# A change to a kernel

A Trainium2 kernel in raw Bass. Each change is traced through the code before it is run; then its result is given, and at the end why.

## The inputs

From the reference program:

~~~python
D_MODEL = 1024
BATCH = 1
SEQ = 512
DEPTH = 2
D_FF = 2816
MLA_HEADS = 4
MLA_NOPE_DIM = 64
MLA_ROPE_DIM = 32
MLA_V_DIM = 64
MLA_Q_LORA = 256
MLA_KV_LORA = 128
DIFF_HEADS = 4
DIFF_QK_DIM = 32
DIFF_V_DIM = 64
NSA_HEADS = 8
NSA_GROUPS = 2
NSA_DK = 64
NSA_DV = 64
CMP_BLOCK = 32
CMP_STRIDE = 16
CMP_HIDDEN = 256
SEL_BLOCK = 64
SEL_TOPK = 16
WINDOW = 512
NSA_Q_BLOCK = 64
ATTN_Q_BLOCK = 128
ROPE_THETA = 10000.0
EPS = 1e-6
NEG = -1e30
FORCE = 1e4
D_MIX = MLA_HEADS * MLA_V_DIM + DIFF_HEADS * DIFF_V_DIM + NSA_HEADS * NSA_DV
IN_SPLITS = (
    MLA_Q_LORA,
    MLA_KV_LORA,
    MLA_ROPE_DIM,
    DIFF_HEADS * 2 * DIFF_QK_DIM,
    DIFF_HEADS * 2 * DIFF_QK_DIM,
    DIFF_HEADS * DIFF_V_DIM,
    NSA_HEADS * NSA_DK,
    3 * 2 * NSA_GROUPS * NSA_DK,
    NSA_HEADS * 3,
)
N_IN = sum(IN_SPLITS)
DEPTH_2 = 1
GRID_W = 64
CTX_LEN = 256
RET_HEADS = 4
RET_DK = 128
RET_DV = 128
RET_CHUNK = 128
GLA_HEADS = 4
GLA_DK = 64
GLA_DV = 128
GLA_RANK = 16
GLA_TAU = 16.0
def setup_inputs(seed=0):
    out = dict(first_inputs(seed))
    for name, value in second_inputs(seed + 1).items():
        if name != "x":
            out[name + "_2"] = value
    return out
def setup_inputs(seed=0):
    import zlib
    import numpy as np
    out = dict(_drawn_inputs(seed))
    spreads = {}
    factors = {'ffn_norm_g': 3.142,
     'mix_norm_g': 2.919,
     'mla_q_norm_g': 8.0,
     'mla_kv_norm_g': 8.0,
     'diff_norm_g': 5.53,
     'nsa_cmp_pos': 8.0,
     'nsa_cmp_b1': 8.0,
     'nsa_gate_b': 8.0,
     'norm1_w_2': 6.953,
     'norm2_w_2': 2.717,
     'ret_norm_w_2': 8.0,
     'gla_norm_w_2': 7.958,
     'norm3_w_2': 7.591}
    for name, (base, spread) in spreads.items():
        noise = np.random.default_rng([zlib.crc32(name.encode()), seed]).standard_normal(out[name].shape)
        drawn = base * np.exp(spread * noise) if base else spread * noise
        out[name] = jnp.asarray(drawn.astype(out[name].dtype))
    for name, factor in factors.items():
        out[name] = (out[name] * factor).astype(out[name].dtype)
    return out
~~~

## The kernel

This version passes the check below. Parts that the changes do not touch are left out, as marked.

~~~python
from contextlib import ExitStack
import numpy as np
import concourse.bass as bass
from concourse import mybir
F32 = mybir.dt.float32
F32R = mybir.dt.float32r
BF16 = mybir.dt.bfloat16
ALU = mybir.AluOpType
ACT = mybir.ActivationFunctionType
AX_X = mybir.AxisListType.X
P = 128
D = 1024
KD = D // P
T = 512
TT = T // P
C = 256
TC = T + C
DEPTH = 2
D_FF = 2816
NF = D_FF // P
# ... lines 21 to 25 left out
MLA_H, MLA_NOPE, MLA_ROPE = 4, 64, 32
MLA_QK = MLA_NOPE + MLA_ROPE
MLA_QR, MLA_KVR = 256, 128
DIFF_H, DIFF_QK = 4, 32
NSA_H, NSA_G = 8, 2
DV = 64
CMP_BLOCK, CMP_STRIDE, CMP_HID = 32, 16, 256
NC = (T - CMP_BLOCK) // CMP_STRIDE + 1
# ... lines 34 to 40 left out
TILES = ([("cq", IN_CQ, 0), ("cq", IN_CQ + P, 1), ("cq", IN_CKV, 2), ("kr", IN_KR, 0), ("ck", CMP_K, 0), ("cv", CMP_V, 0)]
# ... lines 42 to 44 left out
ROW_K = 2
# ... lines 46 to 52 left out
N_MOD = 9
ADA_SLOTS = N_MOD * KD // DEPTH
# ... lines 55 to 57 left out
PAIR_TAPS = CMP_BLOCK // 2
AUX_PAIRS, AUX_RING = 2, 4
AUX_V = PAIR_TAPS // AUX_PAIRS
# ... lines 61 to 77 stand in the diff
PAIRS = GLA_H // 2
GRID_W = 64
TCT = C // P
IN_2 = dict(zip(("rq", "rk", "rv", "rg", "gq", "gk", "gv", "gg", "gates"),
                (int(v) for v in np.cumsum((0, 512, 512, 512, 512, 256, 256, 512, 512 + 2 * GLA_RANK - P)))))
IN_2.update(rk_ctx=IN_2["rk"], gk_ctx=IN_2["gk"])
GATE_ROW = P - 2 * GLA_RANK
SLOTS_2 = []
for _kind, _slots in (("rk", 4), ("rq", 4), ("rk_ctx", 4), ("rv", 4), ("gk", 2), ("gq", 2), ("gk_ctx", 2), ("gv", 4),
                      ("gates", 2), ("rg", 4), ("gg", 4)):
# ... lines 88 to 93 left out
for _s, (_kind, _j, _k0, _nk, _n) in enumerate(SLOTS_2):
    if _k0 + _nk < KD:
        continue
    if _kind in ("rv", "gv"):
        OUTS_2 += [(_s, _kind, 0, _t, _t) for _t in range(TT)]
    if _kind in ("rv", "gv", "rk_ctx", "gk_ctx"):
# ... lines 100 to 125 left out
    def __init__(self, sem, per_layer, start=0):
        self.sem, self.per_layer, self.start = sem, per_layer, start
    def __call__(self, layer, n):
        return self.sem, layer * self.per_layer + (self.start + n)
def build(nc, a, out):
    ctx = ExitStack()
    with ctx:
        top = [(nc.sbuf_base + 63) // 64 * 64]
        def put(name, shape, dt=F32):
            t = nc.alloc_sbuf_tensor_at(name, shape, dt, offset=top[0])
            size = int(np.prod(shape[1:])) * (2 if dt == BF16 else 4)
            top[0] += (size + 31) // 32 * 32
            assert top[0] <= nc.sbuf_usable_end, (name, top[0])
            return t
        def sem(name):
            return ctx.enter_context(nc.semaphore(name))
        def signal(name, per_layer, start=0):
            return Signal(sem(name), per_layer, start)
# ... lines 144 to 148 left out
        h_hi = put("h_hi", [P, KD, T], F32R)
        h_lo = put("h_lo", [P, KD, T], F32R)
        squares_at = top[0]
# ... lines 152 to 157 stand in the diff
        gains = put("gains", [P, 70])
        layer_gains = put("layer_gains", [P, 31])
# ... lines 160 to 165 left out
        ident_b = put("ident_b", [P, P], BF16)
        causal_b = put("causal_b", [P, P], BF16)
# ... lines 168 to 172 left out
        mod = put("mod", [P, 2, N_MOD * KD])
        cond_sum = put("cond_sum", [P, 2])
        decay = put("decay", [P, 2, RET_H])
        top[0] = h_at + (top[0] - h_at + 511) // 512 * 512
        zone = top[0]
# ... lines 178 to 184 left out
        top[0] = zone
# ... lines 186 to 191 left out
        top[0] = zone
# ... lines 193 to 196 left out
        top[0] = zone
        y_rows = put("y_rows", [P, 2, D])
        top[0] = zone
# ... lines 200 to 206 left out
        q_nsa = put("q_nsa", [P, 4, T])
# ... lines 208 to 214 left out
        v_cmp = put("v_cmp", [P, 2, 4 * DV])
        swap = put("swap", [P, P])
        lam_rows = put("lam_rows", [P, 4 * DIFF_QK])
        lam_stats = put("lam_stats", [P, 8])
        diff_gain = put("diff_gain", [P, DV])
        gate_bias = put("gate_bias", [P, 3 * NSA_H])
        gates = put("gates", [P, TT, 3 * NSA_H])
        pos_rows = put("pos_rows", [2 * CMP_BLOCK, P])
        pos_cols = put("pos_cols", [P, 2 * CMP_BLOCK])
        cmp_w2 = put("cmp_w2", [P, 2, 2, DV])
# ... lines 225 to 233 stand in the diff
        latents = put("latents", [P, 3, T])
        latents_hi = put("latents_hi", [P, 3, T], F32R)
        latents_lo = put("latents_lo", [P, 3, T], F32R)
        tok_cmp = nc.alloc_sbuf_tensor_at("tok_cmp", [P, 2, T], F32, offset=zone + 4 * 2 * MLA_H * T)
        top[0] = zone + 4 * (2 * MLA_H * T + TT * MLA_H * DV + 2 * 2 * T + TT * 2 * P + 4 * T + 2 * T + 2 * TT * P)
# ... lines 239 to 250 stand in the diff
        res = put("res", [P, 3, KD, 2])
# ... lines 252 to 259 left out
        top[0] = zone
# ... lines 261 to 276 left out
        def over(name, shape, at, dt=F32):
            return nc.alloc_sbuf_tensor_at(name, shape, dt, offset=at)
        cond = over("cond", [P, KD, COND_M], (nc.sbuf_usable_end - 4 * KD * COND_M) // 32 * 32)
        ada_raw = over("ada_raw", [P, ADA_RING, ADA_K * 2 * P], squares_at)
# ... lines 281 to 304 left out
        psum = ctx.enter_context(nc.psum_tensor("psum", [P, 8, 512], F32))
# ... lines 306 to 324 left out
        scaled = signal("scaled", 4 * NF)
# ... lines 326 to 333 left out
        aux_used = signal("aux_used", 2 * AUX_V + ADA_SLOTS, AUX_RING)
# ... lines 335 to 359 left out
        cmp_kv_done = signal("cmp_kv_done", 1)
# ... lines 361 to 377 stand in the diff
        cmp_pt_ready = signal("cmp_pt_ready", TT)
        cmp_o_done = signal("cmp_o_done", TT)
        cmp_o_ready = signal("cmp_o_ready", TT)
# ... lines 381 to 385 left out
        o_lo_ready = signal("o_lo_ready", 2 * TT)
# ... lines 387 to 474 left out
        def key_values(kind, h, m):
            if kind == "mla":
                return (lambda i: q_mla[0:MLA_QK, h, i]), (lambda n: k_mla[0:MLA_QK, h, 0:n]), (lambda b: v_mla[:, b, h * DV:(h + 1) * DV])
            if kind == "diff":
                r, c = 32 * ((2 * h + m) % 4), (2 * h + m) // 4
                return (lambda i: q_diff[r:r + 32, c, i]), (lambda n: k_diff[r:r + 32, c, 0:n]), (lambda b: v_diff[:, b, h * DV:(h + 1) * DV])
            g, c = h // 4, h % 4
            k, v = (k_slc, v_slc) if kind == "slc" else (k_win, v_win)
            r = DV * g
            return (lambda i: q_nsa[r:r + DV, c, i]), (lambda n: k[r:r + DV, 0:n]), (lambda b: v[:, b, r:r + DV])
        def ada_loaded(layer, n):
# ... lines 486 to 493 stand in the diff
            sp.dma_start(ident[:], a["c_ident"]).then_inc(x_rows_loaded, 16)
# ... lines 495 to 524 left out
            def ffn(layer, s, gate, up, down, done=0):
                for f0, nf in PARTS:
                    turn, _ = slot_of(layer, s)
# ... lines 528 to 530 left out
                    turn, _ = slot_of(layer, s)
# ... lines 532 to 666 left out
        def _(act):
# ... lines 668 to 754 left out
            def mixer_projections(layer):
# ... lines 756 to 850 left out
                for t in range(TT):
# ... lines 852 to 857 left out
                    nc.scalar.activation(v_slc[:, t, :], bank[:, 2 * P:3 * P], ACT.Copy)
                    copy(v_win[:, t, :], bank[:, 3 * P:4 * P])
                next_split(PROJ_SLOTS - 1)
# ... lines 861 to 894 stand in the diff
                    turn, pos = slot_of(layer, OUT_S0 + SLOTS + c)
# ... lines 896 to 900 left out
            rows = [(x_lat, 0, T)]
# ... lines 902 to 904 left out
            nc.scalar.activation(cond[:, :, 0:2], gains_2[:, ROW_COND:ROW_COND + 2 * KD].rearrange("p (g c) -> p c g", g=2), ACT.Silu).then_inc(cond_ready, 1)
# ... lines 906 to 1083 left out
        def _(dve):
# ... lines 1085 to 1214 left out
            def mixer_projections(layer):
# ... lines 1216 to 1233 left out
                def block_taps(v):
# ... lines 1235 to 1239 left out
                    def place(g, odd, x):
                        rows = slice(DV * odd, DV * (odd + 1))
                        for b in range(CMP_BLOCK // CMP_STRIDE):
                            half = CMP_STRIDE // 2
# ... lines 1244 to 1253 left out
                    place(1, 1, tok_cmp[:, v, :]).then_inc(taps_ready.sem, 1)
                nc.vector.memset(v_cmp[:], 0.0)
# ... lines 1256 to 1262 stand in the diff
                dve.wait_ge(*lam_step(layer, 2))
                nc.vector.tensor_scalar(diff_gain[:], diff_gain[:], lam_layer[:, 1:2], None, ALU.mult).then_inc(lam_step.sem, 1)
                dve.wait_ge(*pos_turned(layer, 1))
                nc.vector.tensor_copy(pos_cols[:], psum[:, 7, 0:2 * CMP_BLOCK]).then_inc(pos_ready.sem, 1)
                root_kv = squares[:, 0, 0:T]
                for n, root in enumerate((rstd[:, 0:T], root_kv)):
                    dve.wait_ge(*latent_std(layer, n + 1))
                    nc.vector.reciprocal(root, root).then_inc(turn_read.sem, 1)
# ... lines 1271 to 1307 left out
                nc.vector.tensor_scalar(gates[:], gates[:], 1.0, None, ALU.add).then_inc(gate_step.sem, 1)
                dve.wait_ge(*gate_step(layer, 1))
                nc.vector.reciprocal(gates[:], gates[:]).then_inc(gate_step.sem, 1)
            def cmp_softmax(layer, i):
                n = 2 + 7 * i
# ... lines 1313 to 1323 stand in the diff
                nc.vector.tensor_reduce(cmp_stats[:, 0, :], scores, AX_X, ALU.max).then_inc(cmp_step.sem, 1)
                dve.wait_ge(*cmp_step(layer, n + 2))
                nc.vector.tensor_tensor(scores, scores, wide(cmp_stats[:, 0, :]), ALU.subtract).then_inc(cmp_step.sem, 1)
            def cmp_sums(layer, i):
                n = 2 + 7 * i
                dve.wait_ge(*cmp_exp(layer, i + 1))
                nc.vector.tensor_reduce(cmp_stats[:, 1, :], cmp_p[:, :, 0:NC], AX_X, ALU.add).then_inc(cmp_step.sem, 1)
                dve.wait_ge(*cmp_step(layer, n + 4))
                nc.vector.reciprocal(cmp_stats[:, 1, :], cmp_stats[:, 1, :]).then_inc(cmp_step.sem, 1)
                dve.wait_ge(*cmp_step(layer, n + 5))
                nc.vector.tensor_tensor(cmp_stats[:, 2, :], cmp_stats[:, 1, :],
                                        gates[:, i, :].rearrange("p (h b) -> p h b", b=3)[:, :, 0], ALU.mult).then_inc(cmp_step.sem, 1)
# ... lines 1336 to 1360 stand in the diff
                else:
                    dve.wait_ge(*diff_std(layer, i + 1))
                    nc.vector.reciprocal(diff_stats[:], diff_stats[:]).then_inc(diff_step.sem, 1)
                    dve.wait_ge(*diff_step(layer, 4 * i + 3))
                    nc.vector.tensor_tensor(o, o, wide(diff_stats[:]), ALU.mult).then_inc(diff_step.sem, 1)
                    dve.wait_ge(*diff_step(layer, 4 * i + 4))
                    nc.vector.tensor_tensor(o, o, diff_gain[:].rearrange("p (o d) -> p o d", o=1).broadcast_to([P, DIFF_H, DV]),
                                            ALU.mult).then_inc(diff_ready.sem, 1)
            def turn_o(layer, i):
# ... lines 1370 to 1444 stand in the diff
                for c in range(KD):
                    turn, pos = slot_of(layer, OUT_S0 + c)
                    dve.wait_ge(slot_used, turn * SLOTS + (SLOTS + pos + 1))
                    nc.vector.tensor_tensor(x_lat[:, c, :], psum[:, 6 + c % 2, :], x_lat[:, c, :], ALU.add).then_inc(x_updated.sem, 1)
# ... lines 1449 to 1660 left out
        def _(pe):
# ... lines 1662 to 1747 left out
            def mixer_projections(layer):
# ... lines 1749 to 1871 left out
                for q in range(N_R):
                    weights(ROW_S0 + q)
                    pos = (ROW_S0 + q) % SLOTS
                    for t in range(TT):
# ... lines 1876 to 1880 left out
                            last.then_inc(slot_used, 1)
# ... lines 1882 to 1893 stand in the diff
                pe.wait_ge(*roped(layer, EVENTS - 5))
# ... lines 1895 to 1965 stand in the diff
                    if c >= 2:
# ... lines 1967 to 2193 left out
    rows = np.arange(P) % (dim // 2)
# ... lines 2195 to 2217 left out
        second = i >= middle
# ... lines 2219 to 2269 left out
~~~

## The check

Each version is built for the chip and then run in the instruction-level simulator with its race detector on. The run must end, and the outputs must be finite and agree with the reference within bounds. A version can fail by a data race, a semaphore race, a deadlock, NaN or inf, wrong values, a read of memory that it has not written, or a refusal by the build. The simulator fills memory that was never written with NaN and refuses most reads of bytes that still belong to an earlier tile.

## Change 1, to the kernel above

~~~diff
--- before.py
+++ after.py
@@ -61,17 +61,43 @@
 KEYS_AT, VALUES_AT = 7, 12
 AUX_AT = {at + i: range(v * AUX_V + 2 * i, v * AUX_V + 2 * i + 2) for v, at in enumerate((KEYS_AT, VALUES_AT)) for i in range(AUX_V // 2)}
 PARAMS = 9
-HEADS = ([("mla", h, 0) for h in range(MLA_H)] + [("diff", h, m) for h in range(DIFF_H) for m in range(2)]
-         + [("slc", h, 0) for h in range(NSA_H)] + [("win", h, 0) for h in range(NSA_H)])
-NH = len(HEADS)
-ATT = NH * TT
-SCALED = 2 * DIFF_H // 2 + 2 * NSA_H
-ADA_AT = {6 * i + 1: i for i in range(ADA_SLOTS // 2)}
+GROUPS = ([("mla", 0, [(h, 0) for h in range(MLA_H)])]
+          + [("diff", h0, [(h0 + j, m) for j in range(2) for m in range(2)]) for h0 in (0, 2)]
+          + [(kind, c0, [(4 * g + c0 + j, 0) for j in range(2) for g in range(NSA_G)]) for c0 in (0, 2) for kind in ("slc", "win")])
+NG = len(GROUPS)
+UN = 2 * NG
+NU = UN * TT
+MAPS = 2 * NU
+ADA_STEPS = [UN * i + at for i, steps in enumerate(((5, 12), (2, 6, 9, 13), (2, 5, 8, 10, 13), (1, 3, 5, 7, 9, 11, 13))) for at in steps]
+ADA_AT = {t: n for n, t in enumerate(ADA_STEPS)}
 ADA_K = KD // 2
 ADA_RING = 3
 COND_M = 32
-assert max(ADA_AT) + 3 < ATT and ADA_SLOTS % ADA_RING == 0 and ADA_K * COND_M == P
-AT_TURN, AT_CMP, AT_DIFF = 3, 6, 14
+assert len(ADA_AT) == ADA_SLOTS // 2 and max(ADA_AT) + 1 < NU + 3 and ADA_SLOTS % ADA_RING == 0 and ADA_K * COND_M == P
+AT_CMP, AT_CMP_EXP, AT_TURN, AT_CMP_TURN, AT_CMP_O, AT_DIFF = 1, 3, 5, 6, 8, 10
+SCORE_ORDER, TURN_ORDER = [], []
+for _t in range(NU + 2):
+    _i, _s = divmod(_t, UN)
+    if _t < NU:
+        SCORE_ORDER.append(("unit", _t))
+        if _s == AT_CMP:
+            SCORE_ORDER.append(("cmp", _i))
+    if _t >= 2:
+        TURN_ORDER.append(("unit", _t - 2))
+    if _t < NU:
+        for _at, _kind, _of in ((AT_TURN, "o", _i - 1), (AT_CMP_TURN, "cmp", _i), (AT_CMP_O, "cmp_o", _i)):
+            if _s == _at and _of >= 0:
+                TURN_ORDER.append((_kind, _of))
+TURN_ORDER.append(("o", TT - 1))
+SCORE_AT = {item: n for n, item in enumerate(SCORE_ORDER)}
+TURN_AT = {item: n for n, item in enumerate(TURN_ORDER)}
+def copy_on_dve(u):
+    return u % 4 == 3
+def copies_until(u):
+    return sum(copy_on_dve(n) == copy_on_dve(u) for n in range(u + 1))
+INV_STEPS = {"mla": 1, "diff": 3, "slc": 3, "win": 3}
+def inv_before(w):
+    return sum(INV_STEPS[GROUPS[n % NG][0]] for n in range(w))
 MIX_Y = KD
 RET_H, RET_DK = 4, 128
 GLA_H, GLA_DK, GLA_RANK, GLA_TAU = 4, 64, 16, 16.0
@@ -152,6 +178,7 @@
         squares = put("squares", [P, 2, TC])
         normed_at = top[0]
         normed = put("normed", [P, 2, TC])
+        rstd_at = top[0]
         rstd = put("rstd", [P, TC])
         ident = put("ident", [P, P])
         ones = put("ones", [P, P])
@@ -225,9 +252,9 @@
         cmp_mask = put("cmp_mask", [P, TT, NC])
         cmp_hid = put("cmp_hid", [P, 2, 2, 2, NC])
         k_cmp = put("k_cmp", [P, NC])
-        neg_max = put("neg_max", [P, ATT])
-        exp_sum = put("exp_sum", [P, ATT])
-        scaled_inv = put("scaled_inv", [P, ATT])
+        neg_max = put("neg_max", [P, MAPS])
+        exp_sum = put("exp_sum", [P, MAPS])
+        scaled_inv = put("scaled_inv", [P, MAPS])
         cmp_stats = put("cmp_stats", [P, 3, NSA_H])
         diff_stats = put("diff_stats", [P, DIFF_H])
         latents_at = top[0]
@@ -239,12 +266,17 @@
         cmp_p = put("cmp_p", [P, NSA_H, CMP_BLOCK])
         cmp_pt = put("cmp_pt", [P, 2, P])
         diff_sq = put("diff_sq", [P, DIFF_H, DV])
+        o_first = put("o_first", [P, 2, D // 2])
+        weighted = put("weighted", [P, 4, DV])
+        assert top[0] <= zone + 4 * (2 * MLA_H * T + TT * MLA_H * DV + 2 * 2 * T + TT * 2 * P + 4 * T + 2 * T + 2 * TT * P + 2 * CMP_BLOCK * CMP_BLOCK // 2 + 2 * T)
         top[0] = latents_at
-        probs = put("probs", [P, 2, T])
-        probs_t = put("probs_t", [P, 2, T])
-        o_rows = put("o_rows", [P, 2, D])
-        diff_half = put("diff_half", [P, DV])
-        mod_rows = put("mod_rows", [P, 2 * P])
+        probs = put("probs", [P, 2, 2, T])
+        probs_t = put("probs_t", [P, 2, 2, T])
+        o_nsa_0 = put("o_nsa_0", [P, D // 2])
+        lam_products = put("lam_products", [P, 2 * DIFF_QK])
+        o_nsa_1 = nc.alloc_sbuf_tensor_at("o_nsa_1", [P, D // 2], F32, offset=rstd_at)
+        mod_rows = nc.alloc_sbuf_tensor_at("mod_rows", [P, 2 * P], F32, offset=rstd_at + 4 * D // 2)
+        o_nsa = (o_nsa_0, o_nsa_1)
         top[0] = rope_at
         grid = put("grid", [P, 2, T])
         mod_gain = put("mod_gain", [P, 3, KD, 2])
@@ -361,17 +393,17 @@
         cmp_kv_ready = signal("cmp_kv_ready", 1)
         gate_exp = signal("gate_exp", 1)
         gate_step = signal("gate_step", 2)
-        scores_done = signal("scores_done", ATT)
-        max_ready = signal("max_ready", ATT)
-        exp_ready = signal("exp_ready", ATT)
-        probs_turned = signal("probs_turned", ATT)
-        probs_t_act = signal("probs_t_act", ATT // 2)
-        probs_t_dve = signal("probs_t_dve", ATT // 2)
-        o_done = signal("o_done", ATT)
-        inv_ready = signal("inv_ready", ATT)
-        scaled_ready = signal("scaled_ready", SCALED * TT)
-        o_ready = signal("o_ready", ATT)
-        cmp_scores_done = signal("cmp_scores_done", TT)
+        scores_done = signal("scores_done", NU + TT)
+        max_ready = signal("max_ready", NU)
+        exp_ready = signal("exp_ready", NU)
+        probs_turned = signal("probs_turned", NU)
+        probs_t_act = signal("probs_t_act", sum(not copy_on_dve(u) for u in range(NU)))
+        probs_t_dve = signal("probs_t_dve", sum(copy_on_dve(u) for u in range(NU)))
+        o_done = signal("o_done", NU)
+        inv_ready = signal("inv_ready", inv_before(TT * NG))
+        o_ready = signal("o_ready", TT * NG)
+        ada_read = signal("ada_read", ADA_SLOTS)
+        ada_turned = signal("ada_turned", ADA_SLOTS // 2)
         cmp_step = signal("cmp_step", 7 * TT + 2)
         cmp_exp = signal("cmp_exp", TT)
         cmp_turned = signal("cmp_turned", TT)
@@ -486,8 +518,25 @@
             return aux_loaded[n % ADA_RING](layer, (2 * AUX_V // AUX_RING + n // ADA_RING + 1) * 16)
         def ada_used(layer, n):
             return aux_used(layer, 2 * AUX_V + n)
-        def last_turned(layer, t):
-            return (probs_t_act, probs_t_dve)[t % 2](layer, t // 2 + 1)
+        def probs_copied(layer, u):
+            return (probs_t_dve if copy_on_dve(u) else probs_t_act)(layer, copies_until(u))
+        def scores_read(layer, n):
+            kind, of = SCORE_ORDER[n]
+            return exp_ready(layer, of + 1) if kind == "unit" else cmp_step(layer, 2 + 7 * of + 1)
+        def turn_read_out(layer, n):
+            kind, of = TURN_ORDER[n]
+            if kind == "unit":
+                return probs_copied(layer, of)
+            return {"o": o_lo_ready(layer, 2 * of + 2), "cmp": cmp_pt_ready(layer, of + 1), "cmp_o": cmp_o_ready(layer, of + 1)}[kind]
+        def score_banks(item):
+            return 2 * (SCORE_AT[item] % 2)
+        def unit_maps(u):
+            kind, _, maps = GROUPS[u % UN // 2]
+            return [(kind, *maps[2 * (u % 2) + m]) for m in range(2)]
+        def o_bank():
+            return psum[:, 6, 0:4 * DV]
+        def o_read_out(layer, w):
+            return o_ready(layer, w + 1) if GROUPS[w % NG][0] == "mla" else inv_ready(layer, inv_before(w) + 3)
         block = ctx.enter_context(nc.Block())
         @block.sync
         def _(sp):
@@ -861,34 +910,35 @@
             def turn_o(layer, i):
                 for b in range(2):
                     act.wait_ge(*o_turned(layer, 2 * i + b + 1))
-                    nc.scalar.activation(h_hi[:, 4 * b:4 * b + 4, i * P:(i + 1) * P], psum[:, 6 + b, :].rearrange("p (c q) -> p c q", c=4),
+                    nc.scalar.activation(h_hi[:, 4 * b:4 * b + 4, i * P:(i + 1) * P], psum[:, 4 + b, :].rearrange("p (c q) -> p c q", c=4),
                                          ACT.Copy).then_inc(o_hi_ready.sem, 1)
             def attention(layer):
-                for t in range(ATT + 1):
-                    i, step = t // NH, t % NH
-                    if t < ATT:
+                for t in range(NU + 2):
+                    i, step = divmod(t, UN)
+                    u = t - 2
+                    if u >= 0:
+                        act.wait_ge(*probs_turned(layer, u + 1))
+                        if not copy_on_dve(u):
+                            if u >= 2:
+                                act.wait_ge(*o_done(layer, u - 1))
+                            n = (u // UN + 1) * P
+                            nc.scalar.activation(probs_t[:, u % 2, :, 0:n], psum[:, 4:6, 0:n], ACT.Copy).then_inc(probs_t_act.sem, 1)
+                    if t < NU:
                         act.wait_ge(*max_ready(layer, t + 1))
-                        if t >= 2:
-                            act.wait_ge(*probs_turned(layer, t - 1))
                         n = (i + 1) * P
-                        nc.scalar.activation(probs[:, t % 2, 0:n], psum[:, t % 2, 0:n], ACT.Exp, bias=neg_max[:, t:t + 1],
-                                             accum_out=exp_sum[:, t:t + 1]).then_inc(exp_ready.sem, 1)
-                        if step == AT_TURN + 1 and i > 0:
-                            turn_o(layer, i - 1)
-                        if step == AT_CMP + 2:
+                        for m in range(2):
+                            last = nc.scalar.activation(probs[:, t % 2, m, 0:n], psum[:, score_banks(("unit", t)) + m, 0:n], ACT.Exp,
+                                                        bias=neg_max[:, 2 * t + m:2 * t + m + 1], accum_out=exp_sum[:, 2 * t + m:2 * t + m + 1])
+                        last.then_inc(exp_ready.sem, 1)
+                        if step == AT_CMP_EXP:
                             act.wait_ge(*cmp_step(layer, 2 + 7 * i + 3))
                             nc.scalar.activation(cmp_p[:, :, 0:NC], cmp_p[:, :, 0:NC], ACT.Exp).then_inc(cmp_exp.sem, 1)
-                        if step == AT_DIFF + 2:
+                        if step == AT_TURN and i > 0:
+                            turn_o(layer, i - 1)
+                        if step == AT_DIFF + 1:
                             act.wait_ge(*diff_step(layer, 4 * i + 2))
                             nc.scalar.activation(diff_stats[:], diff_stats[:], ACT.Sqrt, bias=eps[:, 0:1],
                                                  scale=1.0 / DV).then_inc(diff_std.sem, 1)
-                    p = t - 1
-                    if t >= 1 and p % 2 == 0:
-                        act.wait_ge(*probs_turned(layer, p + 1))
-                        if p >= 2:
-                            act.wait_ge(*o_done(layer, p - 1))
-                        n = (p // NH + 1) * P
-                        nc.scalar.activation(probs_t[:, 0, 0:n], psum[:, 2, 0:n], ACT.Copy).then_inc(probs_t_act.sem, 1)
                 turn_o(layer, TT - 1)
             def mixer_output(layer):
                 for c in range(KD):
@@ -1256,7 +1306,7 @@
                 nc.vector.memset(taps[:, :, :, NC:CMP_BLOCK], 0.0)
                 dve.wait_ge(*params_loaded(layer, PARAMS * 16))
                 pairs = lam_rows[:].rearrange("p (a b d) -> p a b d", a=2, b=2)
-                products = diff_half[:].rearrange("p (a d) -> p a d", a=2)
+                products = lam_products[:].rearrange("p (a d) -> p a d", a=2)
                 nc.vector.tensor_tensor(products, pairs[:, :, 0, :], pairs[:, :, 1, :], ALU.mult).then_inc(lam_step.sem, 1)
                 dve.wait_ge(*lam_step(layer, 1))
                 nc.vector.tensor_reduce(lam_stats[:, 0:2], products, AX_X, ALU.add).then_inc(lam_step.sem, 1)
@@ -1313,11 +1363,11 @@
                 scores = cmp_p[:, :, 0:NC]
                 def wide(x):
                     return x.rearrange("p (h o) -> p h o", o=1).broadcast_to([P, NSA_H, NC])
-                dve.wait_ge(*cmp_scores_done(layer, i + 1))
+                dve.wait_ge(*scores_done(layer, SCORE_AT["cmp", i] + 1))
                 if i:
                     dve.wait_ge(*cmp_turned(layer, i))
                 for g in range(NSA_G):
-                    last = nc.vector.tensor_tensor(scores[:, 4 * g:4 * g + 4, :], psum[:, 6 + g, 0:4 * CMP_BLOCK].rearrange("p (h n) -> p h n", h=4)[:, :, 0:NC],
+                    last = nc.vector.tensor_tensor(scores[:, 4 * g:4 * g + 4, :], psum[:, score_banks(("cmp", i)) + g, 0:4 * CMP_BLOCK].rearrange("p (h n) -> p h n", h=4)[:, :, 0:NC],
                                                    cmp_mask[:, i, :].rearrange("p (o n) -> p o n", o=1).broadcast_to([P, 4, NC]), ALU.add)
                 last.then_inc(cmp_step.sem, 1)
                 dve.wait_ge(*cmp_step(layer, n + 1))
@@ -1336,25 +1386,26 @@
                 dve.wait_ge(*cmp_step(layer, n + 6))
                 nc.vector.tensor_scalar(cmp_stats[:, 2, :], cmp_stats[:, 2, :], cmp_any[:, 0:1] if i == 0 else 1.0, None,
                                         ALU.mult).then_inc(cmp_step.sem, 1)
+            def cmp_turn(layer, i):
                 dve.wait_ge(*cmp_turned(layer, i + 1))
                 if i:
                     dve.wait_ge(*cmp_o_done(layer, i))
-                nc.vector.tensor_copy(cmp_pt[:], psum[:, 7, 0:2 * P].rearrange("p (g q) -> p g q", g=2)).then_inc(cmp_pt_ready.sem, 1)
+                nc.vector.tensor_copy(cmp_pt[:], psum[:, 4, 0:2 * P].rearrange("p (g q) -> p g q", g=2)).then_inc(cmp_pt_ready.sem, 1)
             def cmp_output(layer, i):
                 dve.wait_ge(*cmp_o_done(layer, i + 1))
                 dve.wait_ge(*cmp_step(layer, 2 + 7 * i + 7))
                 if i >= 2:
                     dve.wait_ge(*o_turned(layer, 2 * (i - 1)))
-                nc.vector.tensor_tensor(o_rows[:, i % 2, 2 * 256:].rearrange("p (h d) -> p h d", h=NSA_H),
-                                        psum[:, 6, :].rearrange("p (h d) -> p h d", h=NSA_H),
+                nc.vector.tensor_tensor(o_nsa[i % 2][:].rearrange("p (h d) -> p h d", h=NSA_H),
+                                        psum[:, 5, :].rearrange("p (h d) -> p h d", h=NSA_H),
                                         cmp_stats[:, 2, :].rearrange("p (h o) -> p h o", o=1).broadcast_to([P, NSA_H, DV]),
                                         ALU.mult).then_inc(cmp_o_ready.sem, 1)
             def diff_norm(layer, i, half):
-                o = o_rows[:, i % 2, 256:512].rearrange("p (h d) -> p h d", h=DIFF_H)
+                o = o_first[:, i % 2, 256:512].rearrange("p (h d) -> p h d", h=DIFF_H)
                 def wide(x):
                     return x.rearrange("p (h o) -> p h o", o=1).broadcast_to([P, DIFF_H, DV])
                 if half == 0:
-                    dve.wait_ge(*o_ready(layer, i * NH + MLA_H + 2 * DIFF_H))
+                    dve.wait_ge(*o_ready(layer, i * NG + 3))
                     nc.vector.tensor_tensor(diff_sq[:], o, o, ALU.mult).then_inc(diff_step.sem, 1)
                     dve.wait_ge(*diff_step(layer, 4 * i + 1))
                     nc.vector.tensor_reduce(diff_stats[:], diff_sq[:], AX_X, ALU.add).then_inc(diff_step.sem, 1)
@@ -1370,75 +1421,98 @@
                 for b in range(2):
                     dve.wait_ge(*o_hi_ready(layer, 2 * i + b + 1))
                     at = slice(i * P, (i + 1) * P)
-                    nc.vector.tensor_tensor(h_lo[:, 4 * b:4 * b + 4, at], psum[:, 6 + b, :].rearrange("p (c q) -> p c q", c=4),
+                    nc.vector.tensor_tensor(h_lo[:, 4 * b:4 * b + 4, at], psum[:, 4 + b, :].rearrange("p (c q) -> p c q", c=4),
                                             h_hi[:, 4 * b:4 * b + 4, at].bitcast(F32), ALU.subtract).then_inc(o_lo_ready.sem, 1)
             def attention(layer):
-                scaled = 0
-                def head_output(p):
-                    nonlocal scaled
-                    i, (kind, h, m) = p // NH, HEADS[p % NH]
-                    dve.wait_ge(*o_done(layer, p + 1))
-                    beside = psum[:, 4 + p % 2, DV:DV + 2 * P]
-                    if p in ADA_AT:
-                        nc.vector.tensor_copy(mod_rows[:], beside)
-                    if p - 2 in ADA_AT:
-                        at = bass.ds(layer * ADA_SLOTS + 2 * ADA_AT[p - 2], 2)
-                        nc.vector.tensor_tensor(mod[:, :, at], beside.rearrange("p (a g) -> p g a", a=2)[:, 0:2, :], mod[:, :, at], ALU.add)
-                    nc.vector.reciprocal(exp_sum[:, p:p + 1], exp_sum[:, p:p + 1]).then_inc(inv_ready.sem, 1)
-                    dve.wait_ge(*inv_ready(layer, p + 1))
-                    o = psum[:, 4 + p % 2, 0:DV]
-                    factor = exp_sum[:, p:p + 1]
-                    if kind in ("slc", "win") or m == 1:
-                        by = lam_stats[:, 4:5] if m else gates[:, i, 3 * h + (1 if kind == "slc" else 2):3 * h + (2 if kind == "slc" else 3)]
-                        factor = scaled_inv[:, p:p + 1]
-                        nc.vector.tensor_tensor(factor, exp_sum[:, p:p + 1], by, ALU.mult).then_inc(scaled_ready.sem, 1)
-                        scaled += 1
-                        dve.wait_ge(*scaled_ready(layer, scaled))
-                    at = {"mla": 0, "diff": 256, "slc": 512, "win": 512}[kind] + DV * h
-                    dst = o_rows[:, i % 2, at:at + DV]
-                    if kind == "mla" or (kind == "diff" and m == 0):
-                        if i >= 2 and p % NH == 0:
+                def group_factor(w):
+                    i, (kind, at, _) = w // NG, GROUPS[w % NG]
+                    cols = slice(4 * w, 4 * w + 4)
+                    factor = scaled_inv[:, cols]
+                    dve.wait_ge(*exp_ready(layer, 2 * w + 2))
+                    nc.vector.reciprocal(factor, exp_sum[:, cols]).then_inc(inv_ready.sem, 1)
+                    dve.wait_ge(*inv_ready(layer, inv_before(w) + 1))
+                    if kind == "diff":
+                        second = factor.rearrange("p (j m) -> p j m", m=2)[:, :, 1]
+                        nc.vector.tensor_scalar(second, second, lam_stats[:, 4:5], None, ALU.mult).then_inc(inv_ready.sem, 1)
+                    elif kind != "mla":
+                        by = gates[:, i, :].rearrange("p (g c b) -> p c g b", g=NSA_G, b=3)[:, at:at + 2, :, 1 if kind == "slc" else 2]
+                        pairs = factor.rearrange("p (j g) -> p j g", g=NSA_G)
+                        nc.vector.tensor_tensor(pairs, pairs, by, ALU.mult).then_inc(inv_ready.sem, 1)
+                def group_output(w):
+                    i, (kind, at, _) = w // NG, GROUPS[w % NG]
+                    n = inv_before(w)
+                    factor = scaled_inv[:, 4 * w:4 * w + 4]
+                    def wide(x):
+                        return x.rearrange("p (k o) -> p k o", o=1).broadcast_to([P, 4, DV])
+                    dve.wait_ge(*o_done(layer, 2 * w + 2))
+                    o = o_bank().rearrange("p (k d) -> p k d", d=DV)
+                    if kind == "mla":
+                        dve.wait_ge(*inv_ready(layer, n + 1))
+                        if i >= 2:
                             dve.wait_ge(*o_turned(layer, 2 * (i - 1)))
-                        if kind == "diff" and p % NH > MLA_H:
-                            dve.wait_ge(*o_ready(layer, p))
-                        nc.vector.tensor_scalar(dst if kind == "mla" else diff_half[:], o, factor, None, ALU.mult).then_inc(o_ready.sem, 1)
+                        nc.vector.tensor_tensor(o_first[:, i % 2, 0:4 * DV].rearrange("p (k d) -> p k d", d=DV), o, wide(factor),
+                                                ALU.mult).then_inc(o_ready.sem, 1)
+                        return
+                    dve.wait_ge(*inv_ready(layer, n + 2))
+                    if w:
+                        dve.wait_ge(*o_ready(layer, w))
+                    nc.vector.tensor_tensor(weighted[:], o, wide(factor), ALU.mult).then_inc(inv_ready.sem, 1)
+                    dve.wait_ge(*inv_ready(layer, n + 3))
+                    if kind == "diff":
+                        dst = o_first[:, i % 2, (4 + at) * DV:(6 + at) * DV].rearrange("p (j d) -> p j d", d=DV)
+                        two = weighted[:].rearrange("p (j m) d -> p j m d", m=2)
+                        nc.vector.tensor_tensor(dst, two[:, :, 0, :], two[:, :, 1, :], ALU.add).then_inc(o_ready.sem, 1)
                     else:
-                        if kind == "slc":
-                            dve.wait_ge(*cmp_o_ready(layer, i + 1))
-                        else:
-                            dve.wait_ge(*o_ready(layer, p if m else p - NSA_H + 1))
-                        nc.vector.scalar_tensor_tensor(dst, o, factor, diff_half[:] if m else dst, ALU.mult, ALU.add).then_inc(o_ready.sem, 1)
+                        dve.wait_ge(*cmp_o_ready(layer, i + 1))
+                        dst = o_nsa[i % 2][:].rearrange("p (g c d) -> p c g d", g=NSA_G, d=DV)[:, at:at + 2]
+                        nc.vector.tensor_tensor(dst, weighted[:].rearrange("p (j g) d -> p j g d", g=NSA_G), dst, ALU.add).then_inc(o_ready.sem, 1)
                 nc.vector.memset(cmp_p[:], 0.0).then_inc(cmp_step.sem, 1)
                 dve.wait_ge(*cmp_step(layer, 1))
                 nc.vector.memset(cmp_stats[:], 0.0).then_inc(cmp_step.sem, 1)
                 dve.wait_ge(*cmp_step(layer, 2))
-                for t in range(ATT + 3):
-                    i, step = t // NH, t % NH
-                    if t < ATT:
-                        dve.wait_ge(*scores_done(layer, t + 1))
-                        nc.vector.tensor_reduce(neg_max[:, t:t + 1], psum[:, t % 2, 0:(i + 1) * P], AX_X, ALU.max,
+                for t in range(NU + 3):
+                    i, step = divmod(t, UN)
+                    if t < NU:
+                        b = score_banks(("unit", t))
+                        dve.wait_ge(*scores_done(layer, SCORE_AT["unit", t] + 1))
+                        nc.vector.tensor_reduce(neg_max[:, 2 * t:2 * t + 2], psum[:, b:b + 2, 0:(i + 1) * P], AX_X, ALU.max,
                                                 negate=True).then_inc(max_ready.sem, 1)
-                    if t >= 3:
-                        head_output(t - 3)
-                    p = t - 1
-                    if 1 <= p < ATT and p % 2 == 1:
-                        dve.wait_ge(*probs_turned(layer, p + 1))
-                        if p >= 2:
-                            dve.wait_ge(*o_done(layer, p - 1))
-                        n = (p // NH + 1) * P
-                        nc.vector.tensor_copy(probs_t[:, 1, 0:n], psum[:, 3, 0:n]).then_inc(probs_t_dve.sem, 1)
-                    if t < ATT:
-                        if step == AT_TURN + 2 and i > 0:
+                    u = t - 2
+                    if 0 <= u < NU and copy_on_dve(u):
+                        dve.wait_ge(*probs_turned(layer, u + 1))
+                        dve.wait_ge(*o_done(layer, u - 1))
+                        n = (u // UN + 1) * P
+                        nc.vector.tensor_copy(probs_t[:, u % 2, :, 0:n], psum[:, 4:6, 0:n]).then_inc(probs_t_dve.sem, 1)
+                    u = t - 3
+                    if u >= 0 and u % 2:
+                        group_factor(u // 2)
+                    if t < NU:
+                        if step == AT_TURN and i > 0:
                             turn_o(layer, i - 1)
-                        if step == AT_CMP + 1:
+                        if step == AT_CMP_TURN:
+                            cmp_turn(layer, i)
+                        if step == AT_CMP_O:
+                            cmp_output(layer, i)
+                    if u >= 0 and u % 2:
+                        group_output(u // 2)
+                    if t - 1 in ADA_AT:
+                        n = ADA_AT[t - 1]
+                        dve.wait_ge(*ada_turned(layer, n + 1))
+                        at = bass.ds(layer * ADA_SLOTS + 2 * n, 2)
+                        nc.vector.tensor_tensor(mod[:, :, at], psum[:, 7, 2 * P:4 * P].rearrange("p (a g) -> p g a", a=2)[:, 0:2, :], mod[:, :, at],
+                                                ALU.add).then_inc(ada_read.sem, 1)
+                    if t in ADA_AT:
+                        n = ADA_AT[t]
+                        dve.wait_ge(*ada_used(layer, 2 * n + 2))
+                        nc.vector.tensor_copy(mod_rows[:], psum[:, 7, 0:2 * P]).then_inc(ada_read.sem, 1)
+                    if t < NU:
+                        if step == AT_CMP:
                             cmp_softmax(layer, i)
-                        if step == AT_CMP + 5:
+                        if step == AT_CMP_EXP + 1:
                             cmp_sums(layer, i)
-                        if step == AT_CMP + 7:
-                            cmp_output(layer, i)
                         if step == AT_DIFF:
                             diff_norm(layer, i, 0)
-                        if step == AT_DIFF + 4:
+                        if step == AT_DIFF + 2:
                             diff_norm(layer, i, 1)
                 turn_o(layer, TT - 1)
             def mixer_output(layer):
@@ -1882,12 +1956,13 @@
                         elif q == N_R - 1:
                             last.then_inc(rows_done.sem, 1)
             def turn_o(layer, i):
-                pe.wait_ge(*o_ready(layer, (i + 1) * NH))
+                pe.wait_ge(*turn_read_out(layer, TURN_AT["o", i] - 1))
+                pe.wait_ge(*o_ready(layer, (i + 1) * NG))
                 pe.wait_ge(*diff_ready(layer, i + 1))
                 pe.wait_ge(*cmp_o_ready(layer, i + 1))
-                for b in range(2):
+                for b, rows in enumerate((o_first[:, i % 2, :], o_nsa[i % 2][:])):
                     for c in range(4):
-                        last = nc.tensor.transpose(psum[:, 6 + b, c * P:(c + 1) * P], o_rows[:, i % 2, (4 * b + c) * P:(4 * b + c + 1) * P], ident[:])
+                        last = nc.tensor.transpose(psum[:, 4 + b, c * P:(c + 1) * P], rows[:, c * P:(c + 1) * P], ident[:])
                     last.then_inc(o_turned.sem, 1)
             def attention(layer):
                 pe.wait_ge(*copied(layer, ITEMS))
@@ -1895,71 +1970,88 @@
                 pe.wait_ge(*turn_read(layer, EVENTS))
                 pe.wait_ge(*cmp_kv_ready(layer, 1))
                 pe.wait_ge(cond_ready, 2)
-                for t in range(ATT + 2):
-                    i, step = t // NH, t % NH
-                    if t < ATT:
-                        q, k, _ = key_values(*HEADS[step])
-                        if t >= 2:
-                            pe.wait_ge(*exp_ready(layer, t - 1))
+                for t in range(NU + 3):
+                    i, step = divmod(t, UN)
+                    if t < NU:
+                        v = SCORE_AT["unit", t]
+                        if v >= 2:
+                            pe.wait_ge(*scores_read(layer, v - 2))
                         n = (i + 1) * P
-                        nc.tensor.matmul(psum[:, t % 2, 0:n], q(slice(i * P, (i + 1) * P)), k(n), start=True, stop=False)
-                        nc.tensor.matmul(psum[:, t % 2, n - P:n], ident_b[:], causal_b[:], start=False, stop=True).then_inc(scores_done.sem, 1)
+                        banks = [psum[:, score_banks(("unit", t)) + m, :] for m in range(2)]
+                        for m, head in enumerate(unit_maps(t)):
+                            q, k, _ = key_values(*head)
+                            nc.tensor.matmul(banks[m][:, 0:n], q(slice(i * P, (i + 1) * P)), k(n), start=True, stop=False)
+                        for m in range(2):
+                            last = nc.tensor.matmul(banks[m][:, n - P:n], ident_b[:], causal_b[:], start=False, stop=True)
+                        last.then_inc(scores_done.sem, 1)
+                        if step == AT_CMP:
+                            pe.wait_ge(*scores_read(layer, SCORE_AT["cmp", i] - 2))
+                            for c in range(NSA_H // NSA_G):
+                                for g in range(NSA_G):
+                                    rows = slice(DV * g, DV * (g + 1))
+                                    last = nc.tensor.matmul(psum[:, score_banks(("cmp", i)) + g, c * CMP_BLOCK:c * CMP_BLOCK + NC],
+                                                            q_nsa[rows, c, i * P:(i + 1) * P], k_cmp[rows, :], start=True, stop=True)
+                            last.then_inc(scores_done.sem, 1)
+                    u = t - 2
+                    if 0 <= u < NU:
+                        pe.wait_ge(*exp_ready(layer, u + 1))
+                        x = TURN_AT["unit", u]
+                        if x:
+                            pe.wait_ge(*turn_read_out(layer, x - 1))
+                        for m in range(2):
+                            for b in range(u // UN + 1):
+                                last = nc.tensor.transpose(psum[:, 4 + m, b * P:(b + 1) * P], probs[:, u % 2, m, b * P:(b + 1) * P], ident[:])
+                        last.then_inc(probs_turned.sem, 1)
+                    if t < NU:
                         if step == AT_TURN and i > 0:
                             turn_o(layer, i - 1)
-                        if step == AT_CMP:
-                            if i:
-                                pe.wait_ge(*o_lo_ready(layer, 2 * i))
-                            for h in range(NSA_H):
-                                g, c = h // 4, h % 4
-                                rows = slice(DV * g, DV * (g + 1))
-                                last = nc.tensor.matmul(psum[:, 6 + g, c * CMP_BLOCK:c * CMP_BLOCK + NC], q_nsa[rows, c, i * P:(i + 1) * P],
-                                                        k_cmp[rows, :], start=True, stop=True)
-                            last.then_inc(cmp_scores_done.sem, 1)
-                        if step == AT_CMP + 4:
+                        if step == AT_CMP_TURN:
                             pe.wait_ge(*cmp_exp(layer, i + 1))
-                            for g in range(2):
-                                last = nc.tensor.transpose(psum[:, 7, g * P:(g + 1) * P],
+                            pe.wait_ge(*turn_read_out(layer, TURN_AT["cmp", i] - 1))
+                            for g in range(NSA_G):
+                                last = nc.tensor.transpose(psum[:, 4, g * P:(g + 1) * P],
                                                            cmp_p[:, 4 * g:4 * g + 4, :].rearrange("p h n -> p (h n)"), ident[:])
                             last.then_inc(cmp_turned.sem, 1)
-                        if step == AT_CMP + 6:
+                        if step == AT_CMP_O:
                             pe.wait_ge(*cmp_pt_ready(layer, i + 1))
+                            pe.wait_ge(*turn_read_out(layer, TURN_AT["cmp_o", i] - 1))
                             for g in range(NSA_G):
-                                last = nc.tensor.matmul(psum[:, 6, g * 4 * DV:(g + 1) * 4 * DV], cmp_pt[:, g, :], v_cmp[:, g, :],
+                                last = nc.tensor.matmul(psum[:, 5, g * 4 * DV:(g + 1) * 4 * DV], cmp_pt[:, g, :], v_cmp[:, g, :],
                                                         start=True, stop=True)
                             last.then_inc(cmp_o_done.sem, 1)
-                    p = t - 1
-                    if 0 <= p < ATT:
-                        pe.wait_ge(*exp_ready(layer, p + 1))
-                        if p >= 2:
-                            pe.wait_ge(*last_turned(layer, p - 2))
-                        for b in range(p // NH + 1):
-                            last = nc.tensor.transpose(psum[:, 2 + p % 2, b * P:(b + 1) * P], probs[:, p % 2, b * P:(b + 1) * P], ident[:])
-                        last.then_inc(probs_turned.sem, 1)
-                    p = t - 2
-                    if p >= 0:
-                        _, _, v = key_values(*HEADS[p % NH])
-                        pe.wait_ge(*last_turned(layer, p))
-                        if p >= 2:
-                            pe.wait_ge(*o_ready(layer, p - 1))
-                        beside = psum[:, 4 + p % 2, DV:DV + 2 * P]
-                        if p in ADA_AT:
-                            for half in range(2):
-                                n = 2 * ADA_AT[p] + half
-                                pe.wait_ge(*ada_loaded(layer, n))
-                                for k in range(ADA_K):
-                                    last = nc.tensor.matmul(beside[k * COND_M:(k + 1) * COND_M, :], cond[:, half * ADA_K + k, :],
-                                                            ada_raw[:, n % ADA_RING, k * 2 * P:(k + 1) * 2 * P], start=half == 0, stop=half == 1)
-                                last.then_inc(aux_used.sem, 1)
-                        if p - 2 in ADA_AT:
-                            for b in range(2):
-                                nc.tensor.matmul(beside[:, b * P:b * P + 2], mod_rows[:, b * P:(b + 1) * P], cond_sum[:], start=True, stop=True)
-                        for b in range(p // NH + 1):
-                            last = nc.tensor.matmul(psum[:, 4 + p % 2, 0:DV], probs_t[:, p % 2, b * P:(b + 1) * P], v(b),
-                                                    start=b == 0, stop=b == p // NH)
+                    u = t - 3
+                    if u >= 0:
+                        w = u // 2
+                        pe.wait_ge(*probs_copied(layer, u))
+                        if u % 2 == 0 and w:
+                            pe.wait_ge(*o_read_out(layer, w - 1))
+                        for m, head in enumerate(unit_maps(u)):
+                            _, _, v = key_values(*head)
+                            at = (2 * (u % 2) + m) * DV
+                            for b in range(u // UN + 1):
+                                last = nc.tensor.matmul(o_bank()[:, at:at + DV], probs_t[:, u % 2, m, b * P:(b + 1) * P], v(b),
+                                                        start=b == 0, stop=b == u // UN)
                         last.then_inc(o_done.sem, 1)
+                    if t - 1 in ADA_AT:
+                        n = ADA_AT[t - 1]
+                        pe.wait_ge(*ada_read(layer, 2 * n + 1))
+                        for b in range(2):
+                            last = nc.tensor.matmul(psum[:, 7, (2 + b) * P:(2 + b) * P + 2], mod_rows[:, b * P:(b + 1) * P], cond_sum[:], start=True, stop=True)
+                        last.then_inc(ada_turned.sem, 1)
+                    if t in ADA_AT:
+                        n = ADA_AT[t]
+                        if n:
+                            pe.wait_ge(*ada_read(layer, 2 * n))
+                        for half in range(2):
+                            pe.wait_ge(*ada_loaded(layer, 2 * n + half))
+                            for k in range(ADA_K):
+                                last = nc.tensor.matmul(psum[k * COND_M:(k + 1) * COND_M, 7, 0:2 * P], cond[:, half * ADA_K + k, :],
+                                                        ada_raw[:, (2 * n + half) % ADA_RING, k * 2 * P:(k + 1) * 2 * P], start=half == 0, stop=half == 1)
+                            last.then_inc(aux_used.sem, 1)
                 turn_o(layer, TT - 1)
             def mixer_output(layer):
                 pe.wait_ge(*o_lo_ready(layer, 2 * TT))
+                pe.wait_ge(*ada_read(layer, ADA_SLOTS))
                 for c in range(KD):
                     turn, pos = slot_of(layer, OUT_S0 + c)
                     pe.wait_ge(lo_ready, turn * SLOTS + (SLOTS + pos + 1))
~~~

### Trace

1. The hunks in order.
 - Constants: HEADS becomes GROUPS; NG = 1+2+4 = 7, UN = 14, NU = 56, MAPS = 112. ADA_STEPS, SCORE_ORDER, TURN_ORDER and INV_STEPS are new.
 - Memory: `rstd_at`; statistics of 112 columns; `o_first`, `weighted`; `probs` and `probs_t` [P,2,2,T]; `o_nsa_0`; `lam_products`; `o_nsa_1` and `mod_rows` over rstd.
 - Signals: new counts; `ada_read`, `ada_turned`; `cmp_scores_done` and `scaled_ready` go.
 - Helpers for banks and waits.
 - Act: turn_o on banks 4 and 5, new attention loop.
 - DVE: lam products, cmp, diff, group functions, loop.
 - PE: turn_o, loop, mixer_output wait.

2. Counts. NSA groups: c0 in (0,2) times slc, win gives 4, each with 4 maps. Old NH = 4+8+8+8 = 28, ATT = 112 = MAPS, so statistics keep their size. ADA_STEPS has 2+4+5+7 = 18 entries; ADA_SLOTS = 9*8/2 = 36, and 36/2 = 18. The last step is 42+13 = 55; 56 < 59 holds. 36 % 3 = 0.

3. Score banks. SCORE_ORDER per tile has 15 items (14 units and cmp after unit 1), 60 in all = NU+TT, matching `scores_done`. Banks are 0-1 or 2-3 by parity of position. The PE waits `scores_read(v-2)`. Tile 0: units 0, 1 at 0, 1; cmp at 2 (banks 0-1); unit 2 at 3 (banks 2-3); unit 3 at 4 waits on item 2, cmp_step 2+1. cmp at 2 waits for exp_ready 1. For unit 2: v-2 = 1, exp_ready 2. The softmax copying reads banks 0-1 and increments cmp_step to n+1. Closed.

4. Turn banks 4-5. Order per tile: unit t-2 first, then specials at 5, 6, 8. PE: unit transposes, then o, cmp, cmp_o in the same order. Each waits on the previous item's reader. Tile 0 position: units 0..4 (t=2..6) are at 0..4, cmp 5, unit 5 (t=7) 6, unit 6 (t=8) 7, cmp_o 8, unit 7 9. Unit 5 waits cmp_pt_ready 1; unit 7 waits cmp_o_ready 1. At i=1, t=19: unit 17, then o0. turn_o waits its predecessor, unit 17's copy. Unit 18 at t=20 waits o_lo_ready 2; the act's h_hi write precedes the DVE's subtract through o_hi_ready. Final o follows unit 55. Closed.

5. Copy waits. copy_on_dve when u%4 == 3: 14 of 56. copies_until(3)=1 for DVE; act u=0,1,2 gives 1,2,3, u=4 gives 4. Writing probs_t slot u%2 waits `o_done(u-1)`, meaning u-2 finished. `probs` slot t%2 is rewritten by act exp at t; unit t-2's transpose must be finished: act waits `probs_turned(u+1)` with u = t-2, outside the copy test. Closed. exp_sum and neg_max have separate columns; layer 2 reuse follows intervening waits.

6. Deadlock by hand at early trips. t=0: PE scores 0; DVE max; act exp. Is ADA at tile 0 steps 5, 12: PE at t=5, after PV unit 2, waits ada_loaded; matmuls into bank 7; DVE at t=5 copies after ada_used 2n+2. At t=6 PE waits ada_read(1) and transposes; DVE waits ada_turned. At n=1 PE waits ada_read 2. Totals 36, 18. DVE t=5 reaches ada after group_output(0 or 1): t=5, u=2 even, none. t=4: u=1, group_factor(0), group_output(0) waiting o_done 2, PE PV unit 1 at t=4. PE at t=4 waits probs_copied(1), act copy at t=3 before exp 3. Fine.
 At t=1 DVE runs cmp_softmax: waits scores_done 3, which PE emits at t=1. Its own wait is exp_ready(1), from act t=0. Act t=1 needs max_ready 2, earlier on DVE. Closed. cmp_exp at act t=3 needs cmp_step n+3, given at DVE t=1. cmp_sums at DVE t=4 waits cmp_exp. PE cmp transposes at t=6; DVE cmp_turn t=6 precedes nothing unmet: unit 4 copy is act's. PE cmp_o t=8, DVE cmp_output t=8 waits cmp_step n+7 from t=4. PE at t=7 unit 5 waits cmp_pt_ready. Fine.

7. A tight spot: DVE u%4==3, e.g. t=5, u=3: waits probs_turned(4), PE t=5, needing exp_ready(4), act t=3. It waits o_done(2): PE t=4. Fine. PE at t=19 runs turn_o(0): o_ready(7), group 6 output emitted at DVE t with u=13, t=16. diff_ready 1: diff_norm half 1 at step 12. diff half 0 at step 10 waits o_ready(3): group 2's output at u=5, t=8. Act std at step 11 of t=11 needs diff_step 2 from DVE t=10; DVE t=12 waits diff_std. Fine. Act turn_o at t=19 waits o_turned, PE t=19 after unit 17; act has already copied unit 17 (17%4=1) before. DVE unit copies likewise precede. DVE turn_o waits o_hi_ready per b. Fine. Final loop: act t to 57, PE to 58, DVE to 58. u=55 is copied by DVE at t=57; PE PV t=58; group_output(27) at DVE t=58. t-1 in ADA at 56. Closed.

8. O bank 6: `psum[:, 6, 0:256]`, one bank, 4 maps. Units 2w and 2w+1 write disjoint columns, with start=b==0 per map finishing each chain before the next start. Zero region clears bits only, and finished data stays, as the Trainium skill's PSUM page says. PE waits at u even `o_read_out(w-1)`: mla o_ready(w), others inv_ready n+3, the weighted multiplication that reads bank 6. Between 2w and 2w+1 nobody reads. Closed.

9. inv_ready counting. DVE program order: group_factor(w), group_output(w), then w+1, so counts are ordered: mla +1; others +3. Per tile 1+18 = 19, total 76 = inv_before(28). For mla, `inv_ready(n+1)`; factor is read after. In diff, the second multiply waits n+1. `weighted` write waits o_ready(w), whose read was the preceding dst. Closed. o_nsa slc then win: dst updates of win after o_ready(w) via the earlier wait. o_first reuse: only mla waits o_turned; later DVE ops follow in order. cmp_output waits o_turned(2(i-1)): tile i-2 both halves, 2(i-2)+2. Right.

10. Operand layout. Maps in NSA group: j outer, g inner, head 4g+c0+j; gates view "(g c b) -> p c g b" sliced c at:at+2, matching (j g). Output dst "(g c d)->c g d" matches. unit_maps selects 2*(u%2)+m: correct order. Heads key_values r,c: c = h%4 and g = h//4, so the two maps of a unit use row halves 0-63 and 64-127 of PE, into distinct banks. That avoids the row-tile same-bank hazard in scores. For cmp scores: banks by g, as before. PV contraction is 128 rows. For ident_b matmul, full rows after row tiles; different row tiles into one bank: first map rows 0-63 in bank b then full rows in bank b. The old code had the same pair. Diff: h=h0+j, m: rows 32*((2h+m)%4); the pair shares h so differs in rows, banks separate.

11. ADA matmul: `psum[k*32:(k+1)*32, 7, 0:256]`, quadrants k, start half 0; second half accumulates. Between, no other start in bank 7. Next step's columns 256:260 by starts after copy. The DVE reads 256:512 as "(a g)" sliced to g of 2: a=2, g=128, rearranged "p g a" [0:2]: columns 256,257,384,385, matching writes. PE's next ADA waits ada_read(2n). At t where both t-1 and t in ADA: gaps are at least 2. The transposing read of mod_rows ends before the DVE overwrites it, via ada_turned. The mod update waits ada_turned; PE never writes bank 7 meanwhile.

12. Memory. `rstd` is [P,768]: o_nsa_1 512 floats, mod_rows 256, exactly 3072 bytes. Who uses rstd during attention? Its earlier reads are in projections; DVE writes o_nsa_1 at tile 1 (t=22), mod_rows at t=5, and the PE entry wait covers turn_read EVENTS. Readers of rstd in the norm of latents lie in left-out lines, before DVE's attention; gate on PE: DVE's t=5 copy follows ada_used after PE waited for `turn_read(EVENTS)` and `copied(ITEMS)`. The next norm's rstd writes start inside the DVE's mixer_output, behind its `slot_used` waits. But ada_raw lies `squares_at` for ADA_RING*1024*... = 3*ADA_K*256 = 3*4*256 floats = 3072 floats. squares 1536 plus normed 1536 = 3072 floats: ends exactly at rstd. Clean.

13. latents zone: probs 2048 + probs_t 2048 + 512 + 64 = 4672 floats, against latents 3*3*512 = 4608. Old: 1024+1024+2048+64+256 = 4416. So lam_products occupies 4608..4672, past the latents and into whatever follows. What follows? top[0] was reset to a zone address, so the next allocations after latents may not be there; rope_at and others are left out. lam_products was formerly at 4096 to 4160 floats, inside latents_lo, written early, and now is beyond it, so it seems placed there so as not to overlay latents. Its use precedes the latents' end; a collision with subsequent residents cannot be formed from printed lines.

14. The overlay assert covers o_first and weighted: cmp_p 256, cmp_pt 256, diff_sq 256, o_first 1024, weighted 256 = 2048 floats, if nothing else; the bound adds 1024+1024 = 2048. It fits if the zone start is as printed, with preceding left-out lines. Are cmp_p's neighbours live? The second region's occupants are left out; o_first is first written at t=4, after the entry waits of PE.

15. Operand legality: tensor_reduce over `psum[:, b:b+2, 0:n]` crosses two banks, read only. ACT copy from psum [P,2,n] likewise. Vector ops have a single PSUM input. Slot `neg_max` output is two columns. Bank conflicts: act exp reads a bank while PE writes the other pair, and DVE max finishes before exp. At the seam with projections, the PE entry waits hold it.

16. Forecast: every count, order and overlay traced closes. The riskiest access is `mod_rows` and `o_nsa_1` over rstd, closed by `pe.wait_ge(*turn_read(layer, EVENTS))` ahead; the placement of `lam_products` stays undecided by printed lines. A pass is expected.

Verdict before the run: it passes the check (chance of passing: 73 in 100).

### Result

The version passed the check. It also gave the right result on a Trainium2 chip.

## Why change 1 passed

A near version failed with a data race:

~~~text
PsumBankConflict: PSUM bank conflict (core 0): DVE READ(psum) and the earlier PE WRITE(psum) both use PSUM bank 6, partitions 0-31, and nothing orders them: the earlier instruction is PE instruction #2332 and engine DVE is only synchronized with PE instructions through #2330.
Prior Instruction I-11486 :  PE Matmult out=[dt.float32@psum_set+3392:[[4096, 128], [1, 64]]] in=[dt.float32@v_diff_101_set:[[1024, 128], [1, 64]], dt.float32@probs_t_137_set+512:[[2048, 128], [1, 128]]] start_tensor_calc=True stop_tensor_calc=True tile_size=(128, 128) tile_position=(0, 0)  update:S[o_done]++1
[cut]
~~~

From that version to this one (the hunks that bear on the fault; 8 others are left out):

~~~diff
--- before.py
+++ after.py
@@ -533,6 +534,8 @@
             kind, _, maps = GROUPS[u % UN // 2]
             return [(kind, *maps[2 * (u % 2) + m]) for m in range(2)]
-        def o_half(w):
-            return psum[:, 6, w % 2 * 4 * DV:(w % 2 + 1) * 4 * DV]
+        def o_bank():
+            return psum[:, 6, 0:4 * DV]
+        def o_read_out(layer, w):
+            return o_ready(layer, w + 1) if GROUPS[w % NG][0] == "mla" else inv_ready(layer, inv_before(w) + 3)
         block = ctx.enter_context(nc.Block())
         @block.sync
@@ -1422,17 +1425,28 @@
                                             h_hi[:, 4 * b:4 * b + 4, at].bitcast(F32), ALU.subtract).then_inc(o_lo_ready.sem, 1)
             def attention(layer):
+                def group_factor(w):
+                    i, (kind, at, _) = w // NG, GROUPS[w % NG]
+                    cols = slice(4 * w, 4 * w + 4)
+                    factor = scaled_inv[:, cols]
+                    dve.wait_ge(*exp_ready(layer, 2 * w + 2))
+                    nc.vector.reciprocal(factor, exp_sum[:, cols]).then_inc(inv_ready.sem, 1)
+                    dve.wait_ge(*inv_ready(layer, inv_before(w) + 1))
+                    if kind == "diff":
+                        second = factor.rearrange("p (j m) -> p j m", m=2)[:, :, 1]
+                        nc.vector.tensor_scalar(second, second, lam_stats[:, 4:5], None, ALU.mult).then_inc(inv_ready.sem, 1)
+                    elif kind != "mla":
+                        by = gates[:, i, :].rearrange("p (g c b) -> p c g b", g=NSA_G, b=3)[:, at:at + 2, :, 1 if kind == "slc" else 2]
+                        pairs = factor.rearrange("p (j g) -> p j g", g=NSA_G)
+                        nc.vector.tensor_tensor(pairs, pairs, by, ALU.mult).then_inc(inv_ready.sem, 1)
                 def group_output(w):
                     i, (kind, at, _) = w // NG, GROUPS[w % NG]
                     n = inv_before(w)
-                    dve.wait_ge(*o_done(layer, 2 * w + 2))
-                    cols = slice(4 * w, 4 * w + 4)
-                    factor = scaled_inv[:, cols]
+                    factor = scaled_inv[:, 4 * w:4 * w + 4]
                     def wide(x):
                         return x.rearrange("p (k o) -> p k o", o=1).broadcast_to([P, 4, DV])
-                    dve.wait_ge(*exp_ready(layer, 2 * w + 2))
-                    nc.vector.reciprocal(factor, exp_sum[:, cols]).then_inc(inv_ready.sem, 1)
-                    dve.wait_ge(*inv_ready(layer, n + 1))
-                    o = o_half(w).rearrange("p (k d) -> p k d", d=DV)
+                    dve.wait_ge(*o_done(layer, 2 * w + 2))
+                    o = o_bank().rearrange("p (k d) -> p k d", d=DV)
                     if kind == "mla":
+                        dve.wait_ge(*inv_ready(layer, n + 1))
                         if i >= 2:
                             dve.wait_ge(*o_turned(layer, 2 * (i - 1)))
@@ -2016,15 +2024,15 @@
                         w = u // 2
                         pe.wait_ge(*probs_copied(layer, u))
-                        if u % 2 == 0 and w >= 2:
-                            pe.wait_ge(*o_ready(layer, w - 1))
+                        if u % 2 == 0 and w:
+                            pe.wait_ge(*o_read_out(layer, w - 1))
                         for m, head in enumerate(unit_maps(u)):
                             _, _, v = key_values(*head)
                             at = (2 * (u % 2) + m) * DV
                             for b in range(u // UN + 1):
-                                last = nc.tensor.matmul(o_half(w)[:, at:at + DV], probs_t[:, u % 2, m, b * P:(b + 1) * P], v(b),
+                                last = nc.tensor.matmul(o_bank()[:, at:at + DV], probs_t[:, u % 2, m, b * P:(b + 1) * P], v(b),
                                                         start=b == 0, stop=b == u // UN)
                         last.then_inc(o_done.sem, 1)
-                    if t - 2 in ADA_AT:
-                        n = ADA_AT[t - 2]
+                    if t - 1 in ADA_AT:
+                        n = ADA_AT[t - 1]
                         pe.wait_ge(*ada_read(layer, 2 * n + 1))
                         for b in range(2):
~~~

The easiest place to break is PSUM bank 6. All four outputs of group w land in `psum[:, 6, 0:4 * DV]`, the PE starts group w+1 there, and DVE reads the bank in between.

The line that keeps it right is `pe.wait_ge(*o_read_out(layer, w - 1))`, under `if u % 2 == 0 and w:`. Inside `o_read_out`, `w` is the earlier group: after the mla group it waits `o_ready(layer, w + 1)`. After any other group it waits `inv_before(w) + 3`, the increment carried by the `weighted` multiply that reads the bank. In the other direction DVE waits `o_done(layer, 2 * w + 2)`.

The near version split the bank with `o_half(w)` and waited only from `w >= 2`, for `o_ready(layer, w - 1)`. The message's matmul writes `psum_set+3392`. Bank 6 starts at 6 × 512 = 3072, so this is column 320 = 256 + 64: the second half, map 1, with `v_diff` and `probs_t` slot 0. With one block per chain, it is unit 2, group 1 of tile 0. The DVE reader is not printed; it is likely `group_output(0)` on the first half.

Disjoint columns do not help. The message and the Trainium skill's PSUM page agree: two engines in one bank and 32-partition quadrant must be ordered.

The trace in hindsight. Step 8 decided it: it quotes the PE wait on `o_read_out(w-1)` and matches it to the multiply that reads bank 6. Step 16 then names the rstd overlay, not bank 6, as the riskiest access.

Step 11 is false in "columns 256:260": the two matmuls write 256, 257, 384 and 385, as the same step says later.

Step 16 is too broad in "every count, order and overlay traced closes": step 13 left `lam_products`, at floats 4608 to 4672, open, as step 16 itself goes on to say.

That doubt and the rstd readers of step 12 rested on left-out lines; the passing simulator and chip runs showed no fault there. Step 14's "if nothing else" closes in print: `cmp_p` follows the `top[0]` line directly, and 256 + 256 + 256 + 1024 + 256 = 2048 floats meets the bound.

To carry over. When a change lets the PE fill one group's outputs while DVE reads another's, check that a wait orders them per PSUM bank and quadrant, since disjoint columns of one bank still conflict.
